# A change to a kernel

A Trainium2 kernel in raw Bass. Each change is traced through the code before it is run; then its result is given, and at the end why.

## The inputs

From the reference program:

~~~python
D_MODEL = 1024
BATCH = 1
SEQ = 1024
DEPTH = 1
DEC_BATCH = 8
DEC_SEQ = 8
PAST_LEN = 1024
PAGE_SIZE = 128
HEAD_DIM = 64
RWKV_HEADS = 4
RWKV_W = RWKV_HEADS * HEAD_DIM
W_LORA = 32
A_LORA = 32
G_LORA = 64
RWKV_PROJ = 3 * RWKV_W + W_LORA + A_LORA + G_LORA
GN_EPS = 64e-5
GMLP_GROUPS = 4
GMLP_W = GMLP_GROUPS * HEAD_DIM
CHUNK = 128
LN_EPS = 1e-5
SB_HEADS = 8
SB_W = SB_HEADS * HEAD_DIM
Q_BLOCK = 128
SB_BIAS_INIT = -6.0
D_MIX = RWKV_W + GMLP_W + SB_W
P_TOTAL = RWKV_PROJ + 2 * GMLP_W + 3 * SB_W
N_GROUPS = 4
EXPERTS_PER_GROUP = 4
N_EXPERTS = N_GROUPS * EXPERTS_PER_GROUP
TOP_K = 2
D_EXPERT = 256
N_MOD = 6
RMS_EPS = 1e-6
kernel_name = "hymba_rwkv7_gmlp_stickbreak_hmoe_step"
~~~

The reference program's inputs, by name, type and shape:

~~~text
x_prompt: float32 [1, 1024, 1024]
x_sample: float32 [8, 8, 1024]
cache_k: float32 [1, 80, 128, 8, 64]
cache_v: float32 [1, 80, 128, 8, 64]
page_table: int32 [8, 8]
state_rwkv: float32 [1, 8, 4, 64, 64]
state_rwkv_shift: float32 [1, 8, 896]
c_prompt: float32 [1, 1024]
c_sample: float32 [8, 1024]
norm1_g: float32 [1, 1024]
norm2_g: float32 [1, 1024]
w_mod: float32 [1, 1024, 6144]
b_mod: float32 [1, 6144]
w_in: float32 [1, 1024, 2944]
rwkv_mu: float32 [1, 896]
rwkv_w0: float32 [1, 256]
rwkv_w_up: float32 [1, 32, 256]
rwkv_a0: float32 [1, 256]
rwkv_a_up: float32 [1, 32, 256]
rwkv_g_up: float32 [1, 64, 256]
rwkv_k_k: float32 [1, 256]
rwkv_k_a: float32 [1, 256]
rwkv_r_k: float32 [1, 4, 64]
rwkv_ln_g: float32 [1, 256]
rwkv_ln_b: float32 [1, 256]
gmlp_ln_g: float32 [1, 256]
gmlp_ln_b: float32 [1, 256]
gmlp_ws: float32 [1, 4, 128, 128]
gmlp_bs: float32 [1, 4, 128]
sb_bias: float32 [1, 8]
w_out: float32 [1, 1024, 1024]
router_g_w: float32 [1, 1024, 4]
router_g_b: float32 [1, 4]
router_e_w: float32 [1, 1024, 16]
router_e_b: float32 [1, 16]
exp_wg: float32 [1, 16, 1024, 256]
exp_wu: float32 [1, 16, 1024, 256]
exp_wd: float32 [1, 16, 256, 1024]
final_g: float32 [1024]
~~~

## The kernel

This version passes the check below. Parts that the changes do not touch are left out, as marked.

~~~python
from contextlib import ExitStack
import numpy as np
import concourse.bass as bass
from concourse import mybir
F32 = mybir.dt.float32
I32 = mybir.dt.int32
U32 = mybir.dt.uint32
ALU = mybir.AluOpType
ACT = mybir.ActivationFunctionType
AXX = mybir.AxisListType.X
P = 128
D = 1024
KT = D // P
SEQ, SB, ST = 1024, 8, 8
NS = SB * ST
TOK = SEQ + NS
NT = SEQ // P
COLS = ((0, 512), (512, 1024), (1024, TOK))
HD = 64
RW, RH = 256, 4
RPROJ = 896
RF = RPROJ // P
# ... lines 23 to 34 left out
def each(eng, n, body, unroll=2):
    full = n // unroll
    if full > 1:
        with eng.Fori(0, full) as i:
            for u in range(unroll):
                body(i * unroll + u, u, i)
    else:
        for t in range(full * unroll):
            body(t, t % unroll, t // unroll)
    for t in range(full * unroll, n):
        body(t, t % unroll, t // unroll)
# ... lines 46 to 63 left out
class Phase:
# ... lines 65 to 76 left out
    def ps(self, name, shape, dt=F32):
        return self.ctx.enter_context(self.nc.psum_tensor(f"{self.name}_{name}", shape, dt))
# ... lines 79 to 83 left out
def constants(nc, ph, keep):
    ident, head_ones, neg_from, neg_ones = (keep[k] for k in ("ident", "head_ones", "neg_from", "neg_ones"))
# ... lines 86 to 89 left out
        for at, half in enumerate((0, HD)):
# ... lines 91 to 105 left out
MOD_COLS, MOD_M = 512, 32
# ... lines 107 to 111 left out
def load_mod_sampled(eng, dst, mod_rows, what, loaded):
    for b in range(SB):
        eng.dma_start(dst[b * ST:(b + 1) * ST, :],
                      mod_rows[b:b + 1, what * D:(what + 1) * D].to_broadcast([ST, D])).then_inc(loaded, 16)
def front(nc, T, keep):
    hT, v_sb, v_g, R, c_T, ident = (keep[x_] for x_ in ("hT", "v_sb", "v_g", "R", "c_T", "ident"))
    MR, RING, QUADS = SB + 1, 4, P // MOD_M
    w_view = T["w_mod"].rearrange("(k p) n -> p k n", p=P)
# ... lines 120 to 123 left out
    with Phase(nc, "fr") as ph:
# ... lines 125 to 128 left out
        rows = ph.sb("sums", [P, MOD_COLS])
        gain_T, shift_T = ph.sb("gain_T", [P, KT, MR]), ph.sb("shift_T", [P, KT, MR])
        ss, ms, rt, rstd = (ph.sb(x_, [P, NT + 1]) for x_ in ("ss", "ms", "rt", "rstd"))
        ps_c, ps_mod = ph.ps("ps_c", [P, KT + 1, MR]), ph.ps("ps_mod", [P, MOD_COLS])
        ps_T, big = ph.ps("ps_T", [P, MOD_COLS // P, QUADS, MOD_M]), ph.ps("big", [P, 2, 1024])
        build, built = constants(nc, ph, keep)
        names = ("c_loaded bias_loaded silu_done c_turned cT_zeroed cT_ready sq_done ms_done rt_done rstd_done scaled turned "
                 "h_kept mod_step rows_kept mod_turned mod_ready h_by_dve h_by_act s_scaled s_ready v_done vg_kept vs_kept")
        s = {x_: ph.sem(x_) for x_ in names.split()}
        x_loaded = [ph.sem(f"x_loaded{n}") for n in range(NT + 1)]
        w_loaded = [ph.sem(f"w_loaded{u}") for u in range(RING)]
        wv_loaded = ph.sem("wv_loaded")
        def x_of(n):
            return R[0:rows_of(n), n, 0:D] if n < RF else x_own[0:rows_of(n), n - RF, :]
        def ps_h(n):
            return big[:, n % 2, :].rearrange("p (k t) -> p k t", k=KT)
        with nc.Block() as block:
            @block.sync
            def _(sp):
# ... lines 148 to 154 left out
                for k in range(KT):
# ... lines 156 to 158 left out
                    sp.dma_start(w[:, k % RING, :], w_view[:, k, 0:QUADS * MOD_COLS]).then_inc(w_loaded[k % RING], 16)
                for lo, hi, at in ((0, GW, OG + GW), (GW, GW + SBW, OQ + 2 * SBW)):
                    sp.dma_start(wv[:, :, lo:hi], columns[:, :, at:at + hi - lo]).then_inc(wv_loaded, 16)
                sp.wait_ge(s["turned"], 2)
                for x_ in range(2):
                    sp.dma_start(R[:, x_, 0:KT // 2 * GW].rearrange("p (k c) -> p k c", c=GW),
# ... lines 165 to 169 left out
            def _(pool):
                build(pool)
                h_s = hT[:, :, SEQ:TOK].rearrange("p k (b t) -> p k b t", b=SB)
                pool.wait_ge(s["h_kept"], NT + 1)
                pool.wait_ge(s["mod_ready"], 2)
                for k in range(KT):
                    last = nc.gpsimd.tensor_tensor(h_s[:, k, :, :], h_s[:, k, :, :], bc(gain_T[:, k, 0:SB], 2, ST), ALU.mult)
                last.then_inc(s["s_scaled"], 1)
                pool.wait_ge(s["s_scaled"], 1)
                for k in range(KT):
                    last = nc.gpsimd.tensor_tensor(h_s[:, k, :, :], h_s[:, k, :, :], bc(shift_T[:, k, 0:SB], 2, ST), ALU.add)
                last.then_inc(s["s_ready"], 1)
            @block.scalar
            def _(act):
# ... lines 184 to 200 left out
                for half in range(2):
                    for k in range(BY_DVE, KT):
                        at = slice(half * 512, half * 512 + 512)
                        nc.scalar.activation(hT[:, k, at], hT[:, k, at], ACT.Identity, scale=gain_T[:, k, SB:MR],
                                             bias=shift_T[:, k, SB:MR]).then_inc(s["h_by_act"], 1)
                for n in range(NT + 1):
                    m = rows_of(n)
                    act.wait_ge(s["v_done"], n + 1)
                    nc.scalar.activation(v_g[0:m, n, :], big[0:m, n % 2, 0:GW], ACT.Copy).then_inc(s["vg_kept"], 1)
            @block.tensor
            def _(pe):
                pe.wait_ge(built, 10)
                pe.wait_ge(s["silu_done"], 1)
                for k in range(KT):
                    nc.tensor.transpose(ps_c[:, k, :], c_act[:, k * P:(k + 1) * P], ident[0:MR, 0:MR])
                nc.tensor.transpose(ps_c[:, KT, 0:KT], g_rows[:, :], ident[0:KT, 0:KT]).then_inc(s["c_turned"], 1)
# ... lines 217 to 220 left out
                def turn(n):
# ... lines 222 to 225 left out
                    for k in range(KT):
                        last = nc.tensor.transpose(ps_h(n)[:, k, 0:m], x_of(n)[:, k * P:(k + 1) * P], ident[0:m, 0:m])
                    last.then_inc(s["turned"], 1)
                def modulate(k):
                    pe.wait_ge(w_loaded[k % RING], 16 * (k // RING + 1))
# ... lines 231 to 239 left out
                pe.wait_ge(s["rows_kept"], 1)
                for c in range(MOD_COLS // P):
                    last = nc.tensor.transpose(ps_T[:, c, :, :].rearrange("p j m -> p (j m)"), rows[:, c * P:(c + 1) * P], ident[:, :])
                last.then_inc(s["mod_turned"], 1)
                pe.wait_ge(wv_loaded, 32)
                for n in range(NT + 1):
# ... lines 246 to 254 left out
                    for col, lo, hi in ((0, 0, GW), (512, GW, GW + SBW)):
                        for k in range(KT):
                            last = nc.tensor.matmul(big[0:m, n % 2, col:col + hi - lo], hT[:, k, n * P:n * P + m], wv[:, k, lo:hi],
# ... lines 258 to 260 left out
            def _(dve):
# ... lines 262 to 264 left out
                nc.vector.tensor_copy(c_T[:, :, 0:MR], ps_c[:, 0:KT, :]).then_inc(s["cT_ready"], 1)
                nc.vector.tensor_copy(g_T[:, :], ps_c[:, KT, 0:KT]).then_inc(s["cT_ready"], 1)
# ... lines 267 to 275 left out
                def keep_h(n):
                    m = rows_of(n)
                    dve.wait_ge(s["turned"], n + 1)
                    nc.vector.tensor_copy(hT[:, :, n * P:n * P + m], ps_h(n)[:, :, 0:m]).then_inc(s["h_kept"], 1)
# ... lines 280 to 284 left out
                dve.wait_ge(s["mod_step"], KT)
                nc.vector.tensor_copy(rows[:, :], ps_mod[:, :]).then_inc(s["rows_kept"], 1)
                dve.wait_ge(s["mod_turned"], 1)
                def of_chunks(t, what):
                    return t[:, :, :].rearrange("p (j c) m -> p j c m", j=2), ps_T[:, :, 2 * what:2 * what + 2, 0:MR].rearrange("p c j m -> p j c m")
                (shift, shift_ps), (gain, scale_ps) = of_chunks(shift_T, 0), of_chunks(gain_T, 1)
                for j in range(2):
                    last = nc.vector.tensor_copy(shift[:, j], shift_ps[:, j])
                last.then_inc(s["mod_ready"], 1)
                for j in range(2):
                    last = nc.vector.scalar_tensor_tensor(gain[:, j], scale_ps[:, j], 1.0,
                                                          bc(g_T[:, j * KT // 2:(j + 1) * KT // 2], 2, MR), ALU.add, ALU.mult)
                last.then_inc(s["mod_ready"], 1)
                dve.wait_ge(s["mod_ready"], 2)
                dve.wait_ge(s["h_kept"], NT + 1)
                for half in range(2):
                    for k in range(BY_DVE):
                        at = slice(half * 512, half * 512 + 512)
                        nc.vector.tensor_scalar(hT[:, k, at], hT[:, k, at], gain_T[:, k, SB:MR], shift_T[:, k, SB:MR],
                                                ALU.mult, ALU.add).then_inc(s["h_by_dve"], 1)
                for n in range(NT + 1):
                    m = rows_of(n)
                    dve.wait_ge(s["v_done"], n + 1)
                    nc.vector.tensor_copy(v_sb[0:m, n, :], big[0:m, n % 2, 512:1024]).then_inc(s["vs_kept"], 1)
BUILT = 2 * (2 * 4 + 1 + 4 + 1 + 4)
NORM_STEPS = 9
STAGED = 10
LN_STEPS = 20
CLIP = 20.0
STEPS = 21
# ... lines 315 to 320 stand in the diff
        diff = ph.sb("diff", [P, 2, TOK])
# ... lines 322 to 329 stand in the diff
             "mixed", "lasts_kept", "lasts_turned", "rows_kept", "stored"))
        w_loaded = [ph.sem(f"w_loaded{u}") for u in range(2)]
# ... lines 332 to 409 stand in the diff
    def step(ins):
        count[0] += 1
        ins.then_inc(built, 1)
        pool.wait_ge(built, count[0])
    def select(ap, op, base, pattern, mult):
        step(nc.gpsimd.affine_select(out=ap, in_=ap, compare_op=op, fill=0.0, base=base, pattern=pattern,
                                     channel_multiplier=mult))
    for h in range(2):
        rows = slice(h * HD, h * HD + HD)
        for m in masks.values():
            step(nc.gpsimd.memset(m[rows, :, :], 1.0))
            select(m[rows, 0, :], ALU.is_gt, 0, [[-1, C]], 1)
            select(m[rows, 1, :], ALU.is_gt, 0, [[1, C]], -1)
            select(m[rows, 2, :], ALU.is_ge, 0, [[1, C]], -1)
        step(nc.gpsimd.memset(own[rows, :], 1.0))
        for ap, pattern in ((masks["s"][rows, :, :], [[0, 3], [-ST, SB], [0, ST]]), (own[rows, :], [[-ST, SB]])):
            select(ap, ALU.is_ge, 0, pattern, 1)
            select(ap, ALU.is_ge, ST - 1, [[-x_, n_] for x_, n_ in pattern], -1)
        step(nc.gpsimd.tensor_copy(I2[rows, :], ident[rows, rows]))
        for x_ in "ps":
            step(nc.gpsimd.memset(blocks[x_][rows, :, :, :], 0.0))
            step(nc.gpsimd.tensor_copy(blocks[x_][rows, :, h, :], masks[x_][rows, 0:2, :]))
    assert count[0] == BUILT
def rwkv_prepare(nc, T, keep, mod_rows):
    c_T = keep["c_T"]
    MR, QUADS, RING = SB + 1, P // MOD_M, 4
    WIDES = 6 * D // MOD_WIDE - 1
    SPLIT = (range(0, 3), range(3, 6), range(6, KT))
    w_view = T["w_mod"].rearrange("(k p) n -> p k n", p=P)
    R, B, ends, head_ones, gates, bonus = (keep[x_] for x_ in ("R", "B", "ends", "head_ones", "rwkv_g", "bonus"))
    with Phase(nc, "rq") as ph:
        t_w, t_a, t_l, t_k, t_e, t_x, t_y = (ph.sb(x_, [P, TOK])[:, :] for x_ in ("t_w", "t_a", "t_l", "t_k", "t_e", "t_x", "t_y"))
        inside = ph.sb("inside", [P, TOK])
        up = ph.sb("up", [P, RW])
        gd = ph.sb("gd", [P, TOK])
# ... lines 445 to 447 left out
        ps_mod = ph.ps("ps_mod", [P, WIDES, MOD_COLS])
# ... lines 449 to 451 left out
        ps_w, ps_a = ph.ps("ps_w", [P, 1536]), ph.ps("ps_a", [P, 1536])
# ... lines 453 to 456 left out
        with nc.Block() as block:
            @block.sync
            def _(sp):
# ... lines 460 to 470 left out
                def load(i):
                    k, wide = i % KT, i // KT + 1
                    if i >= RING:
                        sp.wait_ge(mod_step, i - RING + 1)
                    sp.dma_start(w_mod[:, i % RING, :], w_view[:, k, wide * MOD_WIDE:(wide + 1) * MOD_WIDE]).then_inc(mod_loaded[i % RING], 16)
# ... lines 476 to 480 left out
                for i in range(WIDES * KT):
                    if i % KT == 0:
                        load_bias(i // KT)
                    load(i)
# ... lines 485 to 488 left out
            def _(pool):
                chunk_masks(nc, pool, keep, masks_built)
            @block.tensor
            def _(pe):
                def up_project(ps, rows, f, done):
                    for lo, hi in COLS:
                        last = nc.tensor.matmul(ps[:, lo:hi], up[rows, f * P:(f + 1) * P], gd[rows, lo:hi],
                                                start=True, stop=True)
                    last.then_inc(done, 1)
                def modulate(wide, part):
                    if part == 0:
# ... lines 500 to 504 left out
                    for k in SPLIT[part]:
# ... lines 506 to 511 left out
                def head_sum(ps, of, done):
                    for lo, hi in COLS:
                        last = nc.tensor.matmul(ps[:, lo:hi], head_ones[:, :], of[:, lo:hi], start=True, stop=True)
# ... lines 515 to 536 left out
            def _(act):
                act.wait_ge(loaded, 16 * 8)
                nc.scalar.activation(gd[0:32, :], R[0:32, 6, :], ACT.Tanh).then_inc(lora_in, 1)
                nc.scalar.activation(gd[64:P, :], R[64:P, 6, :], ACT.Sigmoid).then_inc(lora_in, 1)
                nc.scalar.activation(gd[32:64, :], R[32:64, 6, :], ACT.Copy).then_inc(lora_in, 1)
                for f in range(2):
# ... lines 543 to 545 left out
                    nc.scalar.activation(t_w, ps_w[:, 0:TOK], ACT.Sigmoid, bias=cols["w0"][:, f:f + 1]).then_inc(w_sig, 1)
                    act.wait_ge(a_up, f + 1)
                    nc.scalar.activation(t_a, ps_a[:, 0:TOK], ACT.Sigmoid, bias=cols["a0"][:, f:f + 1]).then_inc(a_sig, 1)
                    nc.scalar.activation(t_k, R[:, 2 + f, :], ACT.Square, scale=cols["k_k"][:, f:f + 1]).then_inc(squared, 1)
# ... lines 550 to 557 left out
                    nc.scalar.activation(gates[:, f, :], ps_w[:, 0:TOK], ACT.Copy).then_inc(g_kept, 1)
                    act.wait_ge(mod_step, (f + 1) * KT)
                    nc.scalar.activation(mod_sum[:, f, :], ps_mod[:, f, :], ACT.Copy).then_inc(mod_kept, 1)
            @block.vector
            def _(dve):
                def of_ends(f):
                    return ((slice(0, SEQ), C, bc(ends[:, f, 0:NC], 2, C)),
                            (slice(SEQ, TOK), ST, bc(ends[:, f, NC:], 2, ST)))
# ... lines 566 to 572 left out
                nc.vector.memset(inside[:, 0:SEQ:C], 0.0).then_inc(const, 1)
                nc.vector.memset(inside[:, SEQ::ST], 0.0).then_inc(const, 1)
# ... lines 575 to 577 left out
                for f in range(2):
                    r, k, v = R[:, f, :], R[:, 2 + f, :], R[:, 4 + f, :]
# ... lines 580 to 586 left out
                    step(nc.vector.tensor_tensor(t_e, t_l, t_w, ALU.subtract))
                    dve.wait_ge(sums, f + 1)
                    step(nc.vector.tensor_scalar(t_y, ps_w[:, 0:TOK], 1e-24, None, ALU.max))
# ... lines 590 to 615 left out
def rwkv_chunks(nc, T, keep):
    gates, bonus = keep["rwkv_g"], keep["bonus"]
    R, B, mT, ends = keep["R"], keep["B"], keep["mT"], keep["ends"]
# ... lines 619 to 624 left out
    with Phase(nc, "rc") as ph:
        RING = 3
# ... lines 627 to 634 left out
        S = ph.sb("S", [P, 2, 2, C])
# ... lines 636 to 641 left out
        bank = [ph.ps(f"bank{x_}", [P, 512]) for x_ in range(8)]
# ... lines 643 to 654 left out
        with nc.Block() as block:
            @block.sync
            def _(sp):
                with nc.allow_non_contiguous_dma(reason="one scalar per feature"):
                    sp.dma_start(ln_g[:, :], T["rwkv_ln_g"].rearrange("a (f p) -> p (a f)", p=P)).then_inc(g["ln_loaded"], 16)
                    sp.dma_start(ln_b[:, :], T["rwkv_ln_b"].rearrange("a (f p) -> p (a f)", p=P)).then_inc(g["ln_loaded"], 16)
                for h in range(2):
                    for f in range(2):
                        sp.dma_start(Ss[HALF[h], f, :, :],
                                     T["state_rwkv"][:, 2 * f + h, :, :].rearrange("b i j -> i b j")).then_inc(g["loaded"], 16)
                sp.wait_ge(g["out_kept"], 2)
                for h in range(2):
                    for f in range(2):
                        sp.dma_start(T["S_prompt"][2 * f + h, :, :], S_out_prompt[HALF[h], f, :]).then_inc(g["stored"], 16)
                        sp.dma_start(T["S_sample"][:, 2 * f + h, :, :].rearrange("b i j -> i b j"),
                                     S_out[HALF[h], f, :, :]).then_inc(g["stored"], 16)
                sp.wait_ge(g["stored"], 8 * 16)
# ... lines 672 to 860 left out
            def _(act):
                nc.scalar.preload_act_table(ACT.Sqrt)
                act.wait_ge(g["S_turned"], 1)
                for f in range(2):
                    nc.scalar.activation(Ss[:, f, :, :].rearrange("p b i -> p (b i)"), bank[f][:, :], ACT.Copy).then_inc(g["S_ready"], 1)
# ... lines 866 to 877 left out
                def keep_y(n):
                    act.wait_ge(g["y_done"], 2 * n + 2)
                    nc.scalar.activation(mT[:, 0:2, n * P:n * P + P].rearrange("p f (c t) -> p c f t", c=2),
                                         ones(4).rearrange("p (c f) t -> p c f t", c=2), ACT.Copy).then_inc(g["y_kept"], 1)
# ... lines 882 to 908 left out
                nc.scalar.activation(mT[:, 0:2, SEQ:TOK], ones(6)[:, 0:2, :], ACT.Copy).then_inc(g["y_kept"], 1)
# ... lines 910 to 1033 left out
def gated_mlp(nc, T, keep):
    hT, mT, v_g, ident = keep["hT"], keep["mT"], keep["v_g"], keep["ident"]
    G = GG * NT
    parts = [(slice(0, P), slice(0, NT), G, 0), (slice(0, NS), slice(NT, NT + 1), GG, 1)]
    with Phase(nc, "gm") as ph:
# ... lines 1039 to 1045 left out
        mixed = ph.sb("mixed", [P, 2, TOK])
        ps_u, ps_m, ps_s = ph.ps("ps_u", [P, 1536]), ph.ps("ps_m", [P, 2, SEQ]), ph.ps("ps_s", [P, 512])
        ps_u1 = ps_m[:, :, :].rearrange("p f t -> p (f t)")
        (loaded, zeroed, masked, u_done, u_kept, gelus, squared, rooted, turned, turned_kept, did, mixes,
         stored) = (ph.sem(x_) for x_ in (
             "loaded", "zeroed", "masked", "u_done", "u_kept", "gelus", "squared", "rooted", "turned",
             "turned_kept", "did", "mixes", "stored"))
        def groups(t, part, size=None):
            rows, tiles, n, _ = part
            return t[rows, tiles, :].rearrange("p t (g c) -> p (t g) c", c=HD)
        with nc.Block() as block:
            @block.sync
            def _(sp):
                sp.dma_start(ws[:, :, :], T["gmlp_ws"].rearrange("g t s -> t g s")).then_inc(loaded, 16)
                sp.dma_start(g[:, :], T["gmlp_ln_g"].to_broadcast([P, GW])).then_inc(loaded, 16)
                sp.dma_start(b[:, :], T["gmlp_ln_b"].to_broadcast([P, GW])).then_inc(loaded, 16)
                for x_ in range(GG):
                    rows = slice(x_ % 2 * HD, x_ % 2 * HD + HD)
                    sp.dma_start(bs[rows, x_ // 2, :], T["gmlp_bs"][x_:x_ + 1, :].to_broadcast([HD, P])).then_inc(loaded, 16)
                    sp.dma_start(bs_s[rows, x_ // 2, :], T["gmlp_bs"][x_:x_ + 1, 0:ST].to_broadcast([HD, ST])).then_inc(loaded, 16)
                sp.wait_ge(zeroed, 1)
                for x_ in range(SB):
                    at = slice(x_ * ST, x_ * ST + ST)
                    sp.dma_start(ws_s[at, :, at], T["gmlp_ws"][:, 0:ST, 0:ST].rearrange("g t s -> t g s")).then_inc(loaded, 16)
                sp.wait_ge(did, LN_STEPS)
                sp.dma_start(T["g_v_sample"], v_g[0:NS, NT, :]).then_inc(stored, 16)
                sp.wait_ge(stored, 16)
            @block.gpsimd
            def _(pool):
                nc.gpsimd.memset(ws_s[:, :, :], 0.0).then_inc(zeroed, 1)
                pool.wait_ge(loaded, 16 * (3 + 2 * GG + SB))
                nc.gpsimd.affine_select(out=ws[:, :, :], in_=ws[:, :, :], compare_op=ALU.is_ge, fill=0.0, base=0,
                                        pattern=[[0, GG], [-1, P]], channel_multiplier=1).then_inc(masked, 1)
                nc.gpsimd.affine_select(out=ws_s[:, :, :], in_=ws_s[:, :, :], compare_op=ALU.is_ge, fill=0.0, base=0,
                                        pattern=[[0, GG], [-1, NS]], channel_multiplier=1).then_inc(masked, 1)
            @block.tensor
            def _(pe):
# ... lines 1083 to 1094 left out
                last.then_inc(turned, 1)
# ... lines 1096 to 1111 left out
            def _(act):
                for rows, tiles, _, _ in parts:
                    nc.scalar.activation(v_g[rows, tiles, :], v_g[rows, tiles, :], ACT.Gelu_apprx_tanh).then_inc(gelus, 1)
                for i, (rows, _, n, _) in enumerate(parts):
                    act.wait_ge(did, LN_STEPS // 2 * i + 6)
                    nc.scalar.activation(st[2][rows, i, 0:n], st[1][rows, i, 0:n], ACT.Sqrt).then_inc(rooted, 1)
                for f, ps in enumerate((ps_u, ps_u1)):
                    act.wait_ge(u_done, f + 1)
                    nc.scalar.activation(mT[:, 2 + f, :], ps[:, 0:TOK], ACT.Gelu_apprx_tanh).then_inc(u_kept, 1)
                act.wait_ge(turned, 1)
                nc.scalar.activation(wsT[:, :, :].rearrange("p g t -> p (g t)"), ps_s[:, :], ACT.Copy).then_inc(turned_kept, 1)
                nc.scalar.activation(ws_sT[:, :, :].rearrange("p g t -> p (g t)"), ps_u[0:NS, 0:GG * NS],
                                     ACT.Copy).then_inc(turned_kept, 1)
# ... lines 1125 to 1160 left out
def attention(nc, T, keep):
    hT, mT, v_sb, v_new, qs, ks = (keep[x_] for x_ in ("hT", "mT", "v_sb", "v_new", "qs", "ks"))
    ident, neg_from, neg_ones = keep["ident"], keep["neg_from"], keep["neg_ones"]
    w_view = T["w_in"].rearrange("(k p) n -> p k n", p=P)
# ... lines 1165 to 1169 left out
        for s, lo, before in zip(tiles, lows, [WT, *lows]):
# ... lines 1171 to 1175 left out
    with Phase(nc, "at") as ph:
# ... lines 1177 to 1201 left out
        with nc.Block() as block:
            @block.sync
            def _(sp):
                sp.dma_start(bias[:, :], T["sb_bias"].to_broadcast([P, SH])).then_inc(g["bias_loaded"], 16)
                def load(j, u, r):
                    wait_apart(sp, g["proj_done"], 2 * j + 2, g["passed"])
                    for x_ in range(2):
                        sp.dma_start(w[:, x_, :, :], w_view[:, :, bass.ds(j * P + (OQ + x_ * SBW), P)]).then_inc(g["w_loaded"], 16)
                    wait_apart(sp, g["k_tok_kept"], j + 2, g["passed"])
                    sp.dma_start(T["k_prompt"].rearrange("(n p) c -> p n c", p=P)[:, :, bass.ds(j * P, P)],
                                 k_tok[:, 0:NT, :]).then_inc(g["k_stored"], 16)
                    sp.dma_start(T["k_sample"][:, bass.ds(j * P, P)], k_tok[0:NS, NT, :]).then_inc(g["k_stored"], 16)
                each(sp, SH // 2, load, 1)
                sp.wait_ge(g["k_stored"], 32 + SH // 2 * 32)
                sp.wait_ge(keep["v_stored"], 32)
            @block.gpsimd
            def _(pool):
                def turn(j, u, r):
                    pool.wait_ge(g["qk_kept"], 4 * j + 4)
                    nc.gpsimd.tensor_copy(ks[:, bass.ds(j, 1), :].squeeze(1), k_s[:, :]).then_inc(g["ks_kept"], 1)
                    pool.wait_ge(g["av_done"], j * NB + 1)
                    nc.gpsimd.tensor_copy(v_pair[:, :, :], v_sb[:, 0:NT, bass.ds(j * P, P)]).then_inc(g["v_staged"], 1)
                    def mask(t, b, done):
                        lo = of(b)[2]
# ... lines 1226 to 1243 left out
            def _(pe):
                pe.sem_inc(g["proj_done"], 2)
                def turn(j, u, r):
                    pe.wait_ge(g["w_loaded"], j * 32 + 32)
# ... lines 1248 to 1258 left out
                    nc.tensor.transpose(ps_ts, k_s[:, :], ident[:, :]).then_inc(g["k_turned"], 1)
                    def scores(i):
                        run, s, lo, _, _, _ = steps[i]
# ... lines 1262 to 1282 left out
                    def values(i):
                        run, s, lo, _, first, final = steps[i]
# ... lines 1285 to 1303 left out
            def _(act):
# ... lines 1305 to 1308 left out
                def turn(j, u, r):
                    act.wait_ge(g["proj_done"], 2 * j + 3)
                    nc.scalar.activation(qk[:, 0, :], ps_q[:, 0:SEQ], ACT.Copy, scale=HD ** -0.5).then_inc(g["qk_kept"], 1)
# ... lines 1312 to 1314 left out
                    nc.scalar.activation(qk[:, 1, :], ps_k[:, 0:SEQ], ACT.Copy).then_inc(g["qk_kept"], 1)
                    act.wait_ge(g["ks_kept"], j + 1)
                    nc.scalar.activation(k_s[:, :], ps_k[:, SEQ:TOK], ACT.Copy).then_inc(g["qk_kept"], 1)
# ... lines 1318 to 1320 left out
                    nc.scalar.activation(k_tok[0:NS, NT, :], ps_ts, ACT.Copy).then_inc(g["k_tok_kept"], 1)
# ... lines 1322 to 1342 left out
            def _(dve):
                dve.sem_inc(g["run_kept"], 1)
                dve.wait_ge(g["bias_loaded"], 16)
                def turn(j, u, r):
# ... lines 1347 to 1357 left out
                    def add_up(b):
                        _, _, lo, before, first, final = of(b)
# ... lines 1360 to 1394 left out
def sampled_attention(nc, T, keep):
    mT, v_new, qs, ks = keep["mT"], keep["v_new"], keep["qs"], keep["ks"]
    ident, neg_from, neg_ones = keep["ident"], keep["neg_from"], keep["neg_ones"]
    FT, HC = SBW // P, SH * ST
    TWO = 2 * ST
# ... lines 1400 to 1403 left out
    with Phase(nc, "sa") as ph:
# ... lines 1405 to 1421 left out
        ps_n, ps_c = ph.ps("ps_n", [P, FT, SB, TWO]), ph.ps("ps_c", [P, FT, SB, TWO])
# ... lines 1423 to 1429 left out
        with nc.Block() as block:
            @block.sync
            def _(sp):
                sp.dma_start(table[:, :], T["page_table"]).then_inc(g["table_loaded"], 16)
                sp.dma_start(bias[:, :], T["sb_bias"].to_broadcast([P, SH])).then_inc(g["bias_loaded"], 16)
                sp.wait_ge(g["table_loaded"], 16)
                def load(b, u, r):
                    wait_apart(sp, g["turned"], b * NPAGE + NPAGE, g["passed"])
                    pages = [sp.value_load(table[0:1, bass.ds(b * NPAGE + n, 1)], min_val=0, max_val=79) for n in range(NPAGE)]
                    for n, page in enumerate(pages):
                        sp.dma_start(k[:, u, n, :], T["cache_k"][bass.ds(page, 1), :, :].squeeze(0)).then_inc(k_loaded[u], 16)
                    wait_apart(sp, g["values_done"], b + 1, g["passed"])
                    for n, page in enumerate(pages):
                        sp.dma_start(v[:, u, n, :], T["cache_v"][bass.ds(page, 1), :, :].squeeze(0)).then_inc(v_loaded[u], 16)
                each(sp, SB, load)
            @block.gpsimd
            def _(pool):
                nc.gpsimd.memset(mask[:, :, :], 1.0).then_inc(g["masked"], 1)
                pool.wait_ge(g["masked"], 1)
                nc.gpsimd.affine_select(out=mask[:, :, :], in_=mask[:, :, :], compare_op=ALU.is_gt, fill=0.0, base=0,
                                        pattern=[[ST, SB], [1, ST]], channel_multiplier=-1).then_inc(g["masked"], 1)
                pool.wait_ge(g["masked"], 2)
                nc.gpsimd.affine_select(out=mask[:, :, :], in_=mask[:, :, :], compare_op=ALU.is_ge, fill=0.0, base=0,
                                        pattern=[[-ST, SB], [0, ST]], channel_multiplier=1).then_inc(g["masked"], 1)
                def stage(b, u, r):
                    wait_apart(pool, g["rows_done"], 2 * b + 2, g["stage_passed"])
                    nc.gpsimd.tensor_copy(q_seq[:, u, :, :], q_all[:, bass.ds(b, 1), :, :].squeeze(1)).then_inc(g["q_staged"], 1)
                pool.wait_ge(g["masked"], 3)
                pool.wait_ge(g["q_ready"], 3)
                each(pool, SB, stage)
            @block.tensor
            def _(pe):
                pe.sem_inc(g["turned"], 2 * NPAGE)
# ... lines 1463 to 1473 left out
                nc.tensor.matmul(flat(ps_c), neg_ones[0:NS, :], flat(zn), start=True, stop=True).then_inc(g["new_cum"], 1)
# ... lines 1475 to 1480 left out
                def turn(b, u, r, half):
                    if half == 0:
                        pe.wait_ge(k_loaded[u], r * (16 * NPAGE) + 16 * NPAGE)
                    for n in range(half * HALF, (half + 1) * HALF):
# ... lines 1485 to 1487 left out
                        last.then_inc(g["turned"], 1)
# ... lines 1489 to 1510 left out
                def values(b, u, r):
                    pe.wait_ge(v_loaded[u], r * (16 * NPAGE) + 16 * NPAGE)
                    pe.wait_ge(g["rows_kept"], b + 1)
# ... lines 1514 to 1519 left out
                def turn_rows(b):
                    pe.wait_ge(g["rows_kept"], b + 2)
# ... lines 1522 to 1550 left out
            def _(act):
# ... lines 1552 to 1560 left out
                def keep_keys(b):
                    for n in range(NPAGE):
                        act.wait_ge(g["turned"], b * NPAGE + n + 1 + 2 * NPAGE)
# ... lines 1564 to 1566 left out
                        nc.scalar.activation(kt[:, half, :, at:at + P], ps_t[:, n % 2, :].rearrange("p (f s) -> p f s", f=FT),
                                             ACT.Copy).then_inc(g["kt_kept"], 1)
# ... lines 1569 to 1588 left out
            def _(dve):
# ... lines 1590 to 1598 left out
                dve.sem_inc(g["rows_kept"], 1)
# ... lines 1600 to 1602 left out
                nc.vector.tensor_copy(q2[0:HD, :, :, 0:ST], qs[0:HD, :, :].rearrange("p f (b t) -> p f b t", b=SB)).then_inc(g["q_ready"], 1)
                nc.vector.tensor_copy(q2[HD:P, :, :, ST:TWO], qs[HD:P, :, :].rearrange("p f (b t) -> p f b t", b=SB)).then_inc(g["q_ready"], 1)
# ... lines 1605 to 1655 left out
                def keep_rows(b):
                    dve.wait_ge(g["values_done"], b + 3)
                    dve.wait_ge(g["y_turned"], b + 1)
                    nc.vector.tensor_copy(y_rows[:, :], ps_y[:, 0:P]).then_inc(g["rows_kept"], 1)
                def keep_output(b):
                    dve.wait_ge(g["y_turned"], b + 2)
                    for x_ in range(2):
                        rows, at = slice(x_ * HD, x_ * HD + HD), slice(x_ * ST, (x_ + 1) * ST)
                        nc.vector.tensor_tensor(mT[rows, KT - FT:KT, bass.ds(b * ST + SEQ, ST)], ps_o[rows, :, at],
                                                y_new[rows, :, bass.ds(b, 1), at].squeeze(2), ALU.add).then_inc(g["y_kept"], 1)
# ... lines 1666 to 1687 left out
def out_project(nc, T, keep, mod_rows, h2_rows):
    mT, x1, logits, ident = keep["mT"], keep["x1"], keep["logits"], keep["ident"]
    NL = NGR + NE
    with Phase(nc, "op") as ph:
# ... lines 1692 to 1701 left out
        ps_o, ps_h, ps_l = ph.ps("ps_o", [P, 2, D]), ph.ps("ps_h", [P, KT, P]), ph.ps("ps_l", [P, NL])
# ... lines 1703 to 1705 left out
        stored = keep["h2_stored"]
        w_loaded = [ph.sem(f"w_loaded{x_}") for x_ in range(2)]
        with nc.Block() as block:
            @block.sync
            def _(sp):
                for x_ in range(2):
                    cols = slice(x_ * 512, x_ * 512 + 512)
                    sp.dma_start(w[:, :, cols], T["w_out"].rearrange("(k p) n -> p k n", p=P)[:, :, cols]).then_inc(w_loaded[x_], 16)
# ... lines 1714 to 1720 left out
                def store(n, u, r):
                    m = rows_of(n)
                    sp.wait_ge(s["h2_done"], n + 1)
                    sp.dma_start(h2_rows[bass.ds(n * P, m), :], h2[0:m, u, :]).then_inc(stored[u], 16)
                each(sp, NT + 1, store)
            @block.gpsimd
            def _(pool):
                pool.sem_inc(s["product_done"], 2)
                def stage(n, u, r):
                    m = rows_of(n)
                    pool.wait_ge(s["product_done"], n + 1)
                    nc.gpsimd.tensor_copy(m_t[:, u, :, 0:m], mT[:, :, bass.ds(n * P, m)]).then_inc(s["staged"], 1)
                each(pool, 2, stage)
                for what, dst in ((2, gate), (4, gain), (3, shift)):
                    load_mod_sampled(pool, dst["s"], mod_rows, what, s["mod_s_loaded"])
                with pool.Fori(1, NT // 2) as i:
                    for u in range(2):
                        stage(i * 2 + u, u, i)
                stage(NT, NT % 2, NT // 2)
            @block.tensor
            def _(pe):
                def product(n, u, half):
                    m, lo = rows_of(n), half * 512
# ... lines 1744 to 1746 left out
                    pe.wait_ge(w_loaded[half], 16)
# ... lines 1748 to 1752 left out
                def turn(n, u):
# ... lines 1754 to 1758 left out
                    last.then_inc(s["turned"], 1)
# ... lines 1760 to 1781 left out
            def _(act):
# ... lines 1783 to 1793 left out
                def evacuate(n, u, r):
                    m = rows_of(n)
                    act.wait_ge(s["turned"], n + 1)
                    act.wait_ge(s["routed"], n + 1)
                    nc.scalar.activation(ht[:, :, 0:m], ps_h[:, :, 0:m], ACT.Copy).then_inc(s["ht_kept"], 1)
                ahead(act, NT + 1, stats, evacuate, back_first=True)
            @block.vector
            def _(dve):
                dve.sem_inc(s["gated_done"], 2)
                for u in range(2):
                    dve.sem_inc(stored[u], 16)
# ... lines 1805 to 1813 left out
                def norm(n, u, r):
# ... lines 1815 to 1832 left out
                    dve.wait_ge(stored[u], r * 16 + 16)
# ... lines 1834 to 1849 left out
        before = ph.sb("before", [P, P])
# ... lines 1851 to 1895 left out
            def _(sp):
                sp.wait_ge(built, 6)
                sp.dma_start(slot_token.rearrange("(p t) a -> p (t a)", p=P), zeros[:, :].bitcast(U32)).then_inc(zeroed, 16)
            @block.tensor
            def _(pe):
                pe.wait_ge(built, 8)
                pe.wait_ge(did, PICKED)
                for out, w in ((ps_before, before), (ps_total, neg_ones)):
                    nc.tensor.matmul(out[:, :, :].rearrange("p n e -> p (n e)"), w[:, :],
                                     chosen[:, :, :].rearrange("p n e -> p (n e)"), start=True, stop=True).then_inc(counted, 1)
            @block.scalar
            def _(act):
                for i, (t, after) in enumerate(((gl, 6), (el, 16))):
                    act.wait_ge(did, after)
                    nc.scalar.activation(t[:, :, :], t[:, :, :], ACT.Exp).then_inc(exped, 1)
# ... lines 1911 to 1980 left out
def experts(nc, T, keep, h2_rows, slot_token, slot_rows):
    ident, unit_expert = keep["ident"], keep["expert"]
# ... lines 1983 to 1992 left out
    with Phase(nc, "ex") as ph:
# ... lines 1994 to 2006 left out
        w1_loaded, wd_loaded, gathered, stored = ([ph.sem(f"{x_}{u}") for u in range(2)] for x_ in (
            "w1_loaded", "wd_loaded", "gathered", "stored"))
        with nc.Block() as block:
            @block.sync
            def _(sp):
# ... lines 2012 to 2023 left out
                def load_w1(u, r):
                    def load(e):
                        for x_, name in enumerate(("exp_wg", "exp_wu")):
                            sp.dma_start(w1[:, u, x_, :, :],
                                         T[name][bass.ds(e, 1), :, :].squeeze(0).rearrange("(p k) f -> p k f", k=KT)).then_inc(w1_loaded[u], 16)
                    wait_apart(sp, s["gu_done"], r * 2 + u + 1, s["passed"])
                    unless_held(u, r, load, lambda: sp.sem_inc(w1_loaded[u], 32))
                def load_wd(u, r):
                    def load(e):
                        sp.dma_start(wd[:, u, :, :], T["exp_wd"][bass.ds(e, 1), :, :].squeeze(0).rearrange("(p k) d -> p k d", k=FK)
                                     ).then_inc(wd_loaded[u], 16)
                    wait_apart(sp, s["down_done"], r * 2 + u + 1, s["passed"])
                    unless_held(u, r, load, lambda: sp.sem_inc(wd_loaded[u], 16))
# ... lines 2037 to 2080 left out
                pe.sem_inc(s["turned"], 2)
# ... lines 2082 to 2197 left out
def combine(nc, T, keep, mod_rows, slot_rows):
    x1, slots, gates = keep["x1"], keep["slots"], keep["gates"]
    with Phase(nc, "cb") as ph:
# ... lines 2201 to 2208 left out
        stored = [ph.sem(f"stored{u}") for u in range(4)]
# ... lines 2210 to 2212 left out
            def _(pool):
                for n in range(NT + 1):
                    m = rows_of(n)
                    for c, rows in enumerate((rows0, rows1)):
                        nc.gpsimd.indirect_dma_start(rows[0:m, n, :], None, slot_rows, bass.IndirectOffsetOnAxis(
                            ap=slots[0:m, n * 2 + c:n * 2 + c + 1], axis=0)).then_inc(gathered[n], 16)
            @block.sync
            def _(sp):
                load_mod(sp, gate["p"], mod_rows, 5, s["loaded"])
                sp.dma_start(final[:, :], T["final_g"].to_broadcast([P, D])).then_inc(s["loaded"], 16)
                load_mod_sampled(sp, gate["s"], mod_rows, 5, s["sampled_loaded"])
                for n in range(NT + 1):
                    m = rows_of(n)
                    sp.wait_ge(s["y_done"], n + 1)
                    out = T["y_sample"] if m == NS else y_tiles[n, :, :]
                    sp.dma_start(out, y[0:m, n % 4, :]).then_inc(stored[n % 4], 16)
                for u in range(4):
                    sp.wait_ge(stored[u], 16 * len(range(u, NT + 1, 4)))
# ... lines 2231 to 2265 left out
                    nc.vector.tensor_tensor(a, a, gate[group][0:m, :], ALU.mult).then_inc(s["mixed"], 1)
# ... lines 2267 to 2288 left out
    keep = {}
# ... lines 2290 to 2300 left out
            keep["R"] = rw.sb("R", [P, RF, TOK])
# ... lines 2302 to 2306 left out
                    keep["hT"] = mix.sb("hT", [P, KT, TOK])
# ... lines 2308 to 2351 left out
    arrays, T = {}, {}
# ... lines 2353 to 2356 left out
        T[name] = nc.dram_tensor(f"in_{name}", a.shape, mybir.dt.from_np(a.dtype), kind="ExternalInput").ap()
    for name, shape, _ in OUTPUTS:
        T[name] = nc.dram_tensor(f"out_{name}", shape, F32, kind="ExternalOutput").ap()
# ... lines 2360 to 2370 left out
~~~

## The check

Each version is built for the chip and then run in the instruction-level simulator with its race detector on. The run must end, and the outputs must be finite and agree with the reference within bounds. A version can fail by a data race, a semaphore race, a deadlock, NaN or inf, wrong values, a read of memory that it has not written, or a refusal by the build. The simulator fills memory that was never written with NaN and refuses most reads of bytes that still belong to an earlier tile. The race detector takes semaphore waits and drains, with what follows from them, as order. Queue order serves between TensorE's matmuls and transposes, except in the row-tile case below; on another engine it does not order a compute instruction's write after an earlier compute instruction's read, whatever the distance. It also counts as data races, when nothing orders them, two engines on one PSUM bank and 32-partition quadrant, reads included; two matmuls from different row tiles of one tiling mode into one bank and quadrant; and two Pool instructions in which different Q7 cores both read or both write the same 16 partitions, the cores being counted from each operand's start partition. A wait on an engine's compute instruction covers its earlier compute instructions. Most reads of SBUF or PSUM bytes last written under another tensor's name are refused, padding included.

## Change 1, to the kernel above

~~~diff
--- before.py
+++ after.py
@@ -315,6 +315,7 @@
 def rwkv_project(nc, T, keep):
     hT, R = keep["hT"], keep["R"]
     w_view = T["w_in"].rearrange("(k p) n -> p k n", p=P)
+    THIRDS = ((0, 363), (363, 726), (726, TOK))
     with Phase(nc, "rp") as ph:
         w = ph.sb("w", [P, 2, KT, P])
         p_at = ph.sb("p_at", [P, 2, 1 + TOK])
@@ -322,8 +323,9 @@
         mu = ph.sb("mu", [P, RF])
         carried, carried_T = ph.sb("carried", [SB, RPROJ]), ph.sb("carried_T", [P, RF, SB])
         lasts, last_rows = ph.sb("lasts", [P, RF, SB + 1]), ph.sb("last_rows", [SB + 1, RF, P])
-        ps = ph.ps("ps", [P, 2, 1536])
-        ps_c, ps_l = ph.ps("ps_c", [P, RF, SB]), ps[0:SB + 1, 1, :]
+        ps = ph.ps("ps", [P, 2, 3, 512])
+        ps_c, ps_l = ph.ps("ps_c", [P, RF, SB]), ph.ps("ps_l", [P, 512])
+        turned = lambda f: ps_l[0:SB + 1, f % 4 * P:f % 4 * P + P] if f < RF - 1 else ps[0:SB + 1, 0, 0, 512 - P:512]
         (small_loaded, zeroed, carried_turned, carried_kept, projected, p_kept, diffed, fixed, mixed, lasts_kept,
          lasts_turned, rows_kept, stored) = (ph.sem(x_) for x_ in (
              "small_loaded", "zeroed", "carried_turned", "carried_kept", "projected", "p_kept", "diffed", "fixed",
@@ -332,78 +334,97 @@
         with nc.Block() as block:
             @block.sync
             def _(sp):
+                def load(n):
+                    if n >= 2:
+                        sp.wait_ge(projected, 3 * (n - 1))
+                    sp.dma_start(w[:, n % 2, :, :], w_view[:, :, n * P:(n + 1) * P]).then_inc(w_loaded[n % 2], 16)
+                load(0)
+                load(1)
                 sp.dma_start(carried[:, :], T["state_rwkv_shift"]).then_inc(small_loaded, 16)
                 with nc.allow_non_contiguous_dma(reason="one scalar per feature"):
                     sp.dma_start(mu[:, :], T["rwkv_mu"].rearrange("a (f p) -> p (a f)", p=P)).then_inc(small_loaded, 16)
-                def load(n, u, r):
-                    sp.wait_ge(projected, n + 1)
-                    sp.dma_start(w[:, u, :, :], w_view[:, :, bass.ds(n * P, P)]).then_inc(w_loaded[u], 16)
-                each(sp, RF, load)
-                sp.wait_ge(rows_kept, 1)
+                for n in range(2, RF):
+                    load(n)
                 rows = last_rows[:, :, :].rearrange("b f p -> b (f p)")
-                sp.dma_start(T["shift_prompt"], rows[0:1, :]).then_inc(stored, 16)
-                sp.dma_start(T["shift_sample"], rows[1:SB + 1, :]).then_inc(stored, 16)
-                sp.wait_ge(stored, 32)
+                for part, (lo, hi) in enumerate(((0, 4 * P), (4 * P, RPROJ - P), (RPROJ - P, RPROJ))):
+                    sp.wait_ge(rows_kept, part + 1)
+                    sp.dma_start(T["shift_prompt"][:, lo:hi], rows[0:1, lo:hi]).then_inc(stored, 16)
+                    sp.dma_start(T["shift_sample"][:, lo:hi], rows[1:SB + 1, lo:hi]).then_inc(stored, 16)
+                sp.wait_ge(stored, 96)
             @block.tensor
             def _(pe):
-                pe.sem_inc(projected, 2)
-                pe.wait_ge(small_loaded, 32)
-                for f in range(RF):
-                    last = nc.tensor.transpose(ps_c[:, f, :], carried[:, f * P:(f + 1) * P], keep["ident"][0:SB, 0:SB])
-                last.then_inc(carried_turned, 1)
-                def project(n, u, r):
-                    pe.wait_ge(w_loaded[u], r * 16 + 16)
-                    pe.wait_ge(p_kept, n + 1)
-                    for lo, hi in COLS:
+                def turn_lasts(fs):
+                    for f in fs:
+                        pe.wait_ge(lasts_kept, f + 1)
+                        last = nc.tensor.transpose(turned(f), lasts[:, f, :], keep["ident"][:, :])
+                    last.then_inc(lasts_turned, 1)
+                for n in range(RF):
+                    pe.wait_ge(w_loaded[n % 2], n // 2 * 16 + 16)
+                    for c, (lo, hi) in enumerate(THIRDS):
+                        if n >= 2:
+                            pe.wait_ge(p_kept, 3 * (n - 2) + c + 1)
                         for k in range(KT):
-                            last = nc.tensor.matmul(ps[:, u, lo:hi], w[:, u, k, :], hT[:, k, lo:hi],
+                            last = nc.tensor.matmul(ps[:, n % 2, c, 0:hi - lo], w[:, n % 2, k, :], hT[:, k, lo:hi],
                                                     start=(k == 0), stop=(k == KT - 1))
-                    last.then_inc(projected, 1)
-                each(pe, RF, project)
-                pe.wait_ge(lasts_kept, RF + 2)
-                for f in range(RF):
-                    last = nc.tensor.transpose(ps_l[:, f * P:(f + 1) * P], lasts[:, f, :], keep["ident"][:, :])
-                last.then_inc(lasts_turned, 1)
+                        last.then_inc(projected, 1)
+                    if n == 0:
+                        pe.wait_ge(small_loaded, 32)
+                        for f in range(RF):
+                            last = nc.tensor.transpose(ps_c[:, f, :], carried[:, f * P:(f + 1) * P], keep["ident"][0:SB, 0:SB])
+                        last.then_inc(carried_turned, 1)
+                    if n == 5:
+                        turn_lasts(range(0, 4))
+                pe.wait_ge(rows_kept, 1)
+                turn_lasts(range(4, RF - 1))
+                turn_lasts([RF - 1])
             @block.scalar
             def _(act):
-                act.sem_inc(p_kept, 2)
-                act.wait_ge(carried_turned, 1)
-                nc.scalar.activation(carried_T[:, :, :], ps_c[:, :, :], ACT.Copy).then_inc(carried_kept, 1)
                 act.wait_ge(zeroed, 1)
-                def evacuate(n, u, r):
-                    act.wait_ge(projected, n + 3)
-                    act.wait_ge(mixed, n + 1)
-                    act.wait_ge(lasts_kept, n + 1)
-                    nc.scalar.activation(p_at[:, u, 1:], ps[:, u, 0:TOK], ACT.Copy).then_inc(p_kept, 1)
-                each(act, RF, evacuate)
-                act.wait_ge(lasts_turned, 1)
-                nc.scalar.activation(last_rows[:, :, :].rearrange("b f p -> b (f p)"), ps_l[:, 0:RPROJ],
-                                     ACT.Copy).then_inc(rows_kept, 1)
-            @block.gpsimd
-            def _(pool):
-                pool.sem_inc(lasts_kept, 2)
-                def keep_last(n, u, r):
-                    pool.wait_ge(p_kept, n + 3)
-                    nc.gpsimd.tensor_copy(lasts[:, bass.ds(n, 1), :].squeeze(1),
-                                          p_at[:, u, SEQ:1 + TOK:ST]).then_inc(lasts_kept, 1)
-                each(pool, RF, keep_last)
+                def keep_rows(lo, hi):
+                    rows = ps_l[0:SB + 1, 0:(hi - lo) * P] if hi < RF else turned(lo)
+                    nc.scalar.activation(last_rows[:, lo:hi, :].rearrange("b f p -> b (f p)"), rows,
+                                         ACT.Copy).then_inc(rows_kept, 1)
+                for n in range(RF):
+                    for c, (lo, hi) in enumerate(THIRDS):
+                        act.wait_ge(projected, 3 * n + c + 1)
+                        if n >= 2:
+                            act.wait_ge(mixed, 3 * (n - 2) + 3)
+                            act.wait_ge(lasts_kept, n - 1)
+                        nc.scalar.activation(p_at[:, n % 2, 1 + lo:1 + hi], ps[:, n % 2, c, 0:hi - lo], ACT.Copy).then_inc(p_kept, 1)
+                    if n == 0:
+                        act.wait_ge(carried_turned, 1)
+                        nc.scalar.activation(carried_T[:, :, :], ps_c[:, :, :], ACT.Copy).then_inc(carried_kept, 1)
+                    act.wait_ge(p_kept, 3 * n + 3)
+                    nc.scalar.activation(lasts[:, n, :], p_at[:, n % 2, SEQ:1 + TOK:ST], ACT.Copy).then_inc(lasts_kept, 1)
+                    if n == 5:
+                        act.wait_ge(lasts_turned, 1)
+                        keep_rows(0, 4)
+                act.wait_ge(lasts_turned, 2)
+                keep_rows(4, RF - 1)
+                act.wait_ge(lasts_turned, 3)
+                keep_rows(RF - 1, RF)
             @block.vector
             def _(dve):
-                dve.sem_inc(mixed, 2)
                 nc.vector.memset(p_at[:, :, 0:1], 0.0).then_inc(zeroed, 1)
-                dve.wait_ge(carried_kept, 1)
-                def mix(n, u, r):
-                    dve.wait_ge(p_kept, n + 3)
-                    nc.vector.tensor_tensor(diff[:, u, :], p_at[:, u, 0:TOK], p_at[:, u, 1:],
-                                            ALU.subtract).then_inc(diffed, 1)
-                    dve.wait_ge(diffed, n + 1)
-                    nc.vector.tensor_tensor(diff[:, u, SEQ::ST], carried_T[:, bass.ds(n, 1), :].squeeze(1),
-                                            p_at[:, u, 1 + SEQ::ST], ALU.subtract).then_inc(fixed, 1)
-                    dve.wait_ge(fixed, n + 1)
-                    nc.vector.scalar_tensor_tensor(R[:, bass.ds(n, 1), :].squeeze(1), diff[:, u, :],
-                                                   mu[:, bass.ds(n, 1)], p_at[:, u, 1:],
-                                                   ALU.mult, ALU.add).then_inc(mixed, 1)
-                each(dve, RF, mix)
+                for n in range(RF):
+                    u = n % 2
+                    for c, (lo, hi) in enumerate(THIRDS):
+                        dve.wait_ge(p_kept, 3 * n + c + 1)
+                        if n >= 2:
+                            dve.wait_ge(mixed, 3 * (n - 1))
+                        nc.vector.tensor_tensor(diff[:, u, lo:hi], p_at[:, u, lo:hi], p_at[:, u, 1 + lo:1 + hi],
+                                                ALU.subtract).then_inc(diffed, 1)
+                        dve.wait_ge(diffed, 3 * n + c + 1)
+                        if c == 2:
+                            dve.wait_ge(carried_kept, 1)
+                            nc.vector.tensor_tensor(diff[:, u, SEQ::ST], carried_T[:, n, :],
+                                                    p_at[:, u, 1 + SEQ::ST], ALU.subtract).then_inc(fixed, 1)
+                            dve.wait_ge(fixed, n + 1)
+                        if c == 0:
+                            dve.wait_ge(small_loaded, 32)
+                        nc.vector.scalar_tensor_tensor(R[:, n, lo:hi], diff[:, u, lo:hi],
+                                                       mu[:, n:n + 1], p_at[:, u, 1 + lo:1 + hi],
+                                                       ALU.mult, ALU.add).then_inc(mixed, 1)
 def chunk_masks(nc, pool, keep, built):
     masks, blocks, own, I2, ident = (keep[x_] for x_ in ("masks", "blocks", "own", "I2", "ident"))
     count = [0]
~~~

### Trace

1. Hunks in order.
 - Adds `THIRDS = ((0,363),(363,726),(726,1088))`.
 - `ps` becomes [P,2,3,512]. `ps_l` becomes its own [P,512] PSUM tensor. `turned(f)` names the target of each last-row transpose.
 - SP: `load` unrolled with new `projected` thresholds, weight loads 0 and 1 placed first, outputs stored in three column parts, `stored` 96.
 - PE: `projected` incremented per third, carried transposes after n=0, last-row transposes in three groups.
 - ACT: evacuates by thirds, takes over `lasts` from Pool, writes `last_rows` in three pieces.
 - Pool block removed, with its `p_kept` wait and the `lasts_kept` pre-increment of 2.
 - DVE: subtract, fix and mix by thirds. The pre-increments of `projected`, `p_kept` and `mixed` are gone.

2. PSUM space and banks. `ps` is 2·3·512·4 = 12288 bytes, six banks. `ps_c` is 7·8·4 = 224 bytes and `ps_l` 2048. If tensors were packed without padding, `ps_l` would begin at 12512 and `turned(3)` would cross a bank. Does the allocator pad? In `front`, `ps_c` of 9·9·4 = 324 bytes stands before `ps_mod` and `big`, which take 512-column outputs, each confined to one bank. That works in the running kernel only if tensors start on banks. So the total is 6+1+1 = 8 banks, and `rwkv_chunks` opens eight banks by itself, so no persistent PSUM tensor takes one. Each `ps[:, u, c, 0:363]` sits at the start of its own bank.

3. Weight loads. `load(0)` and `load(1)` have no wait and write fresh slots. `load(2)` waits `projected` 3, meaning n=0's three groups, the last readers of slot 0. `load(4)` waits 9 = n=0..2. `load(6)` waits 15 = n=0..4. Could two DMAs share `w_loaded[0]` in flight? `load(2)` follows `projected` 3, whose PE instructions followed `pe.wait_ge(w_loaded[0], 16)`, so the first has landed. PE thresholds for n=0,2,4,6 are 16,32,48,64, matching four loads. The odd slot gets three: 16,32,48.

4. Small loads. Both DMAs are issued before `load(2)` blocks. PE waits `small_loaded` 32 after n=0's matmuls. DVE waits it at c==0 before reading `mu`. Both users wait the full 32, so which DMA lands first does not matter.

5. PE writes against ACT reads. n=2, c=0: `p_kept` ≥ 1, the evacuation of bank (0,0) at n=0. n=2, c=2: ≥ 3. n=6, c=1: 3·4+2 = 14, which is n=4, c=1. The thresholds name the exact predecessor of each bank. While ACT reads bank (u,c), PE writes another bank, and a return waits for the copy. `ps_c` is read only after `carried_turned`, and nothing else enters its bank.

6. `p_at` evacuation. Writes cover 1:364, 364:727, 727:1089; column 0 is the memset. DVE c=0 reads 0:363 and 1:364. c=1 reads 363:726 and 364:727. c=2 reads 726:1088 and 727:1089. Each read end was written by that third or an earlier one, covered by `dve.wait_ge(p_kept, 3 * n + c + 1)`. Is the memset of column 0 ordered before DVE's own read? `zeroed` is waited by ACT before its first evacuation, and DVE waits that one's `p_kept`, which gives the order.

7. `p_at` reuse. At n=2 ACT waits `mixed` 3 and `lasts_kept` 1. `mixed` 3 is the last DVE instruction of n=0, covering its subtracts and fix. `lasts_kept` 1 is ACT's own earlier read of slot 0, so same-engine write after read is closed by a semaphore. At n=6: `mixed` 15, `lasts_kept` 5, both n=4.

8. `lasts` moved to ACT. It waits `p_kept` 3n+3 on its own engine before reading `p_at[:, u, 1024:1089:8]`, indices 1024..1088, nine elements, equal to SB+1. Index 1024 holds token 1023, inside the last third. Each `lasts[:, n, :]` is written once.

9. DVE chain. `diff` for n=2 waits `mixed` 3 = 3·(n-1), n=0's final reader of slot 0. For n=6 it is 15. The mix of c waits `diffed` 3n+c+1. At c==2 the fix writes columns 1024,1032,..,1080, all within 726:1088, after `diffed` 3n+3. `p_at[:, u, 1025::8]` gives 1025..1081, eight elements, as does `carried_T[:, n, :]`. `fixed` n+1 is awaited before the mix reads. `carried_kept` guards `carried_T` on every c==2. `R[:, n, lo:hi]` pieces are disjoint and tile 0:1088.

10. Last rows. At n==5 PE waits `lasts_kept` 1..4 and writes four 128-column blocks of `ps_l`, incrementing `lasts_turned` to 1. ACT after n=5 waits 1 and copies 512 columns to `last_rows[:, 0:4]`. PE then runs n=6, waits `rows_kept` 1, and rewrites `ps_l` columns 0:256 for f=4,5 (f%4 = 0,1) after `lasts_kept` 5 and 6. The overwrite follows ACT's read through `rows_kept`. ACT's `keep_rows(4, 6)` has hi=6 < 7 and reads 256 columns. `keep_rows(6, 7)` takes `turned(6)`.

11. `turned(6)` is `ps[0:9, 0, 0, 384:512]`, in the bank of n=6's first third, which uses columns 0:363. Might it collide with ACT's read of that bank? PE waits `lasts_kept` 7, and ACT issues that copy after waiting `p_kept` 21, later than the read of (0,0) at 19. No bank conflict remains. Matmul sums there are finished, so the transpose clearing written bits disturbs no accumulation. ACT's simultaneous read of `ps_l` is in another bank. The final read waits `lasts_turned` 3.

12. Circular waits? ACT at n=5 waits `lasts_turned` 1; PE needs for it only `lasts_kept` 4, issued by ACT at n=3, and n=5's matmuls, needing `p_kept` up to 12. ACT's evacuation of n=5 needs `mixed` 12, DVE's n=3. DVE n=0, c=2 needs `carried_kept`, which needs `carried_turned`, which needs only `small_loaded` and n=0's matmuls. PE after n=6 waits `rows_kept` 1, from ACT's n=5 turn. ACT n=6 then needs `projected` 19..21, already issued by PE ahead of that wait. No cycle forms.

13. Stores. Parts 0:512, 512:768, 768:896 wait `rows_kept` 1, 2, 3, and match pieces f=0..3, 4..5, 6. Six DMAs of 16 give 96. Only the complete total is waited for.

14. Operand rules. Outputs are at most 363 fp32 columns, under 512. All PSUM reads are by ACT, Pool has no work, and offsets are whole fp32 elements. Transposes of [128,9] into [9,128] keep the former shape. Every semaphore has one incrementing engine or ordered DMAs.

15. Weighing: no fault came out. The riskiest new access is the f=6 transpose into bank (0,0) of `ps`, closed by `pe.wait_ge(lasts_kept, f + 1)` behind `act.wait_ge(p_kept, 3 * n + 3)`. The next is `ps_l` reuse, closed by `pe.wait_ge(rows_kept, 1)`. The forecast is that the version passes.

Verdict before the run: it passes the check (chance of passing: 92 in 100).

### Result

The version passed the check. It also gave the right result on a Trainium2 chip.

## Why change 1 passed

A near version failed with a data race:

~~~text
PsumBankConflict: PSUM bank conflict (core 0): PE WRITE(rp_ps_l) and the earlier Activation READ(rp_ps_l) both use PSUM bank 7, partitions 0-31, and nothing orders them: the earlier instruction is Activation instruction #73 and engine PE is only synchronized with Activation instructions through #72.
Prior Instruction I-1226 : ACT Activation wait:S[rp_lasts_turned]>=2 out=[dt.float32@rp_last_rows_set+512:[[896, 9], [1, 256]]] in=[dt.float32@rp_ps_l_set:[[512, 9], [1, 256]], 0, 1, 0] func=ActivationFunctionType.Copy  update:S[rp_rows_kept]++1
[cut]
~~~

From that version to this one:

~~~diff
--- before.py
+++ after.py
@@ -326,4 +326,5 @@
         ps = ph.ps("ps", [P, 2, 3, 512])
         ps_c, ps_l = ph.ps("ps_c", [P, RF, SB]), ph.ps("ps_l", [P, 512])
+        turned = lambda f: ps_l[0:SB + 1, f % 4 * P:f % 4 * P + P] if f < RF - 1 else ps[0:SB + 1, 0, 0, 512 - P:512]
         (small_loaded, zeroed, carried_turned, carried_kept, projected, p_kept, diffed, fixed, mixed, lasts_kept,
          lasts_turned, rows_kept, stored) = (ph.sem(x_) for x_ in (
@@ -356,6 +357,5 @@
                     for f in fs:
                         pe.wait_ge(lasts_kept, f + 1)
-                        at = f % 4 * P
-                        last = nc.tensor.transpose(ps_l[0:SB + 1, at:at + P], lasts[:, f, :], keep["ident"][:, :])
+                        last = nc.tensor.transpose(turned(f), lasts[:, f, :], keep["ident"][:, :])
                     last.then_inc(lasts_turned, 1)
                 for n in range(RF):
@@ -381,6 +381,7 @@
             def _(act):
                 act.wait_ge(zeroed, 1)
-                def keep_rows(lo, hi, at):
-                    nc.scalar.activation(last_rows[:, lo:hi, :].rearrange("b f p -> b (f p)"), ps_l[0:SB + 1, at:at + (hi - lo) * P],
+                def keep_rows(lo, hi):
+                    rows = ps_l[0:SB + 1, 0:(hi - lo) * P] if hi < RF else turned(lo)
+                    nc.scalar.activation(last_rows[:, lo:hi, :].rearrange("b f p -> b (f p)"), rows,
                                          ACT.Copy).then_inc(rows_kept, 1)
                 for n in range(RF):
@@ -398,9 +399,9 @@
                     if n == 5:
                         act.wait_ge(lasts_turned, 1)
-                        keep_rows(0, 4, 0)
+                        keep_rows(0, 4)
                 act.wait_ge(lasts_turned, 2)
-                keep_rows(4, RF - 1, 0)
+                keep_rows(4, RF - 1)
                 act.wait_ge(lasts_turned, 3)
-                keep_rows(RF - 1, RF, 2 * P)
+                keep_rows(RF - 1, RF)
             @block.vector
             def _(dve):
~~~

The easiest place to break is the last transpose, f = 6. PE issues it straight after `turn_lasts(range(4, RF - 1))`. ACT may then still be in `keep_rows(4, RF - 1)`, reading `ps_l` columns 0:256. The waits on ACT nearest before that transpose are `rows_kept` 1, which covers the first copy, and `lasts_kept` 5, 6 and 7, all of which ACT raises before the second copy.

The near version wrote f = 6 to `ps_l` columns 256:384. Its columns were disjoint from the read, but the bank was the same. The message names the ACT read of 9 rows by 256 columns after `rp_lasts_turned` ≥ 2, and PE synchronized only through #72. The PE write is not printed in full; it is likely the f = 6 transpose.

Here `turned(6)` is `ps[0:SB + 1, 0, 0, 512 - P:512]`, in another bank. That bank's last reader is the n = 6, c = 0 evacuation, which makes `p_kept` 19. ACT waits `p_kept` 21 before the copy that makes `lasts_kept` 7, and PE's `pe.wait_ge(lasts_kept, f + 1)` waits for that.

The rule that two engines on one bank and 32-partition quadrant need an order, reads included, is in the message and on the Trainium skill's PSUM page.

The trace in hindsight. The forecast was right. Step 11 decided it: it orders the f = 6 write behind the read at `p_kept` 19, and puts ACT's overlapping read of `ps_l` in another bank, which is the pair the near version failed on. Step 10 correctly closes the f = 4, 5 reuse by `rows_kept` 1.

Step 14 is false in "one incrementing engine or ordered DMAs". The two `small_loaded` DMAs and the six `stored` DMAs are not ordered by completion. They are safe because only the totals 32 and 96 are awaited, as steps 4 and 13 say.

Step 2 inferred bank padding from another phase. The message's `rp_ps_l` in bank 7 agrees with it.

To carry over. When small PE outputs share a PSUM bank in separate groups, check each later write against the other engine's copy of the earlier group by bank and quadrant, not by column. Where the output is moved to another bank, check that a wait covers that bank's last reader.
